# A change to a kernel

A Trainium2 kernel in raw Bass. Each change is traced through the code before it is run; then its result is given, and at the end why.

## The inputs

From the reference program:

~~~python
D_MODEL = 1024
BATCH = 1
SEQ = 256
DEPTH = 1
RWKV_WIDTH = D_MODEL // 2
RWKV_HEAD = 64
RWKV_HEADS = RWKV_WIDTH // RWKV_HEAD
DECAY_RANK = 64
AAA_RANK = 64
GATE_RANK = 128
RWKV_SPLITS = (RWKV_WIDTH, 2 * RWKV_WIDTH, 3 * RWKV_WIDTH,
               3 * RWKV_WIDTH + DECAY_RANK, 3 * RWKV_WIDTH + DECAY_RANK + AAA_RANK)
N_RWKV_COLS = 3 * RWKV_WIDTH + DECAY_RANK + AAA_RANK + GATE_RANK
LNX_EPS = 64e-5
S5_WIDTH = D_MODEL // 2
S5_GROUP = 16
S5_GROUPS = S5_WIDTH // S5_GROUP
S5_STATE = 64
STEP_MIN = 1e-3
STEP_MAX = 1e-1
N_IN_COLS = N_RWKV_COLS + S5_WIDTH + 2 * D_MODEL
D_FF = 256 * ((8 * D_MODEL // 3 + 255) // 256)
CONV_WIDTH = 3
NORM_EPS = 1e-6
DEPTH_2 = 2
CTX_LEN = 256
GRID_W = 64
GLA_HEADS = 4
GLA_KEY = D_MODEL // 2
GLA_VAL = D_MODEL
GLA_DK = GLA_KEY // GLA_HEADS
GLA_DV = GLA_VAL // GLA_HEADS
GLA_GATE_RANK = 16
GLA_TAU = 16.0
GLA_CHUNK = 64
MLA_HEADS = D_MODEL // 128
MLA_Q_RANK = 3 * D_MODEL // 8
MLA_KV_RANK = D_MODEL // 4
MLA_NOPE = 128
def setup_inputs(seed=0):
    out = dict(first_inputs(seed))
    for name, value in second_inputs(seed + 1).items():
        if name != "x":
            out[name + "_2"] = value
    return out
def setup_inputs(seed=0):
    import zlib
    import numpy as np
    out = dict(_drawn_inputs(seed))
    spreads = {}
    factors = {'b_gate': 8.0,
     'rwkv_w2': 8.0,
     'rwkv_lnx_b': 4.528,
     's5_a_re': 8.0,
     's5_b_glu': 8.0,
     'ffn_conv_b': 3.477,
     'ctx_2': 8.0,
     'c_ctx_2': 8.0,
     'b_ada_2': 6.305,
     'b_in_2': 8.0,
     'gla_wa_f_2': 8.0,
     'gla_ba_f_2': 44.443,
     'gla_wa_b_2': 8.0,
     'gla_ba_b_2': 33.67,
     'gla_norm_g_2': 8.0,
     'mla_q_norm_2': 8.0,
     'mla_kv_norm_2': 8.0,
     'mla_wuq_2': 8.0,
     'mla_wukv_2': 6.327,
     'mla_wo_2': 6.447,
     'conv_dw_2': 2.856,
     'conv_db_2': 8.0,
     'conv_ln_g_2': 35.404,
     'conv_ln_b_2': 64.0,
     'ffn_db_2': 8.0}
    for name, (base, spread) in spreads.items():
        noise = np.random.default_rng([zlib.crc32(name.encode()), seed]).standard_normal(out[name].shape)
        drawn = base * np.exp(spread * noise) if base else spread * noise
        out[name] = __import__('jax').numpy.asarray(drawn.astype(out[name].dtype))
    for name, factor in factors.items():
        out[name] = (out[name] * factor).astype(out[name].dtype)
    return out
~~~

## The kernel

This version passes the check below. Parts that the changes do not touch are left out, as marked.

~~~python
from contextlib import ExitStack
import numpy as np
import concourse.bass as bass
from concourse import mybir
P = 128
F32 = mybir.dt.float32
U32 = mybir.dt.uint32
ALU = mybir.AluOpType
ACT = mybir.ActivationFunctionType
AX_X = mybir.AxisListType.X
D = 1024
DT = D // P
TX = 256
# ... lines 14 to 25 left out
FT = FF1 // P
LAYERS = 2
GH, GDK, GDV = 4, 128, 256
# ... lines 29 to 31 left out
ALPHA = (2.0 * LAYERS) ** 0.25
CW = 31
CPAD = (CW - 1) // 2
IN0 = dict(q=0, k=512, v=1024, r=2048, f=3072, b=3088, cq=3104, ckv=3488, kr=3744, ca=3808, cg=4832, gate=5856)
PRS = 3
# ... lines 37 to 43 stand in the diff
ADA_FFN1 = ()
RING = 6
WARM = 12
SLAB = 8
BANKS = 8
ADA = 6 * D // 512
CONDW = 32 + 2 * (ADA - 1)
# ... lines 51 to 66 left out
def shape_tables():
# ... lines 68 to 78 left out
    one = np.concatenate([t[n] for n in ONE_NAMES], 1)
# ... lines 80 to 98 left out
    part = np.zeros((P, P))
    part[[64 * e + s for e in range(2) for s in swapped(64)], np.arange(P)] = 1
    return one, np.concatenate(mats + masks + [rope, twice.astype(np.float32), part.astype(np.float32)], 1)
ONE_NAMES = ["ident", "blk64", "low16 up16", "lowoff id64", "up64 upd64", "strips"]
# ... lines 103 to 106 left out
TWO_TURN = TWO_ROPE + 2 * TX
TWO_COLS = TWO_TURN + 2 * P
# ... lines 109 to 145 left out
PARAMS = param_specs()
# ... lines 147 to 150 left out
        self.tag, self.l, self.up, self.down, self.hn, self.src, self.ready = tag, l, up, down, n // 2, src, ready
        self.z, self.zz, self.u, self.turns, self.down_turns, self.wsum, self.part = z, zz, u, turns, down_turns, wsum, part
# ... lines 153 to 169 left out
        self.hn, self.wsum, self.part, self.seq = hn, wsum, part, seq
    def before(self, key, back=1):
        i = self.seq.index(key) - back
        return self.seq[i] if i >= 0 else None
class Steps:
    def __init__(self, sem, table):
        self.sem, self.table, self.n = sem, table, 0
    def step(self, name=None):
        self.n += 1
        if name is not None:
            self.table[name] = (self.sem, self.n)
        return 1
def build(nc, t_in, out, known):
    table, stream, slab_last, job_of, slab_at = {}, [], {}, {}, {}
    ctx = ExitStack()
    with ctx:
        total = 53200
        sb = ctx.enter_context(nc.sbuf_tensor("sb", [P, total], F32))
        ps = ctx.enter_context(nc.psum_tensor("ps", [P, BANKS, 512], F32))
        sem = lambda n: ctx.enter_context(nc.semaphore(n))
# ... lines 190 to 196 stand in the diff
            return a.rearrange("p a b c -> p (a b c)")
        def flat(a):
            return a.rearrange("p a b -> p (a b)")
        def alloc(*shape):
            n = int(np.prod(shape))
            a = sb[:, top[0]:top[0] + n]
            top[0] += n
            assert top[0] <= total, top[0]
            if len(shape) == 2:
                a = a.rearrange("p (a b) -> p a b", b=shape[1])
            elif len(shape) == 3:
                a = a.rearrange("p (a b c) -> p a b c", b=shape[1], c=shape[2])
            return a
        ring = alloc(RING, SLAB, P)
        par = alloc(len(PARAMS))
        one = alloc(len(ONE_NAMES), P)
        C = {n: one[:, i, :] for i, n in enumerate(ONE_NAMES)}
# ... lines 214 to 216 left out
        mod = alloc(LAYERS, 48, 2)
# ... lines 218 to 220 left out
        coef = alloc(LAYERS * 2, 2 * DT, 2)
        cond = alloc(DT, CONDW)
        base_top = top[0]
        def pc(key, i=0, n=1):
            c = PCOL[(key, i)] if (key, i) in PCOL else PCOL[key + (i,)]
            return par[:, c:c + n]
        pe = act = ve = po = None
        names = dict(loaded, V=vector_steps, A=scalar_steps, G=pool_steps, T=tensor_jobs)
        T, A, V, G = (Steps(x, table) for x in "TAVG")
# ... lines 230 to 233 left out
        def at(step):
            return step_of(step)[1]
# ... lines 236 to 247 left out
        rows1 = alloc(ROWS_1)
# ... lines 249 to 309 left out
        H = alloc(DT, 512)
        b2_mark = top[0]
        two = alloc(TWO_COLS)
# ... lines 313 to 382 left out
        u2 = alloc(FT, 512)
# ... lines 384 to 386 left out
        ffn2 = [Ffn(("f2", l), l, "ffn_wup_2", "ffn_wdown_2", w, H, ("A", ("H", l, 1, DT - 1)), z2_of[l], None, u2,
# ... lines 388 to 394 left out
        after_qk, o_at, rg_at = e_top + GH * 9 * P, e_top + 12288, e_top + 16384
        in_src, in_pairs, out_src, gate_src, out_pairs, conv_src, mix_src, mix_pairs = [], [], [], [], [], [], [], []
        for l, w in enumerate((512, TX)):
# ... lines 398 to 401 left out
            out_src.append(Source(("out", l), w // 2, lambda k: O[:, k, :], O, turns_at(rg_at, w // 2)))
            out_pairs.append(Pairs(w // 2, sums_at(b2_mark + 8960), parts_at(b2_mark + 8960 + 3072, w // 2),
# ... lines 404 to 406 left out
            mix_pairs.append(Pairs(w // 2, sums_at(b2_mark + 8960), parts_at(b2_mark + 8960 + 3072, w // 2),
                                   [("cp", l, m) for m in (2, 4, 6)] + [("wp", l, m) for m in (2, 4, 6)]))
        after_turns = e_top + 7168 + 16 * TX
        glu_pairs = [Pairs(w // 2, [area(a, 3, 4, P) for a in (e_top + 7168 - 4 * P - 3 * 4 * P, e_top - 896)], parts_at(after_turns, w // 2),
                           ([("up2", l, m) for m in range(6)] + [("cqp", l, 0), ("up2", l, 6), ("ckvp", l, 0), ("up2", l, 7)]) if l == 0
# ... lines 412 to 417 stand in the diff
        mo_src = Source(("mo", 0), TX, lambda k: mO[:, k, :], mO, turns_at(mla_at + 4096, TX))
        mo_pairs = Pairs(TX, [area(mla_at + 18432, 3, 4, P), area(mla_at + 8192, 3, 4, P)], parts_at(mla_at + 10240, TX),
# ... lines 420 to 423 left out
        cl_squares = [lnS, lnq[:, 0], lnq[:, 1]] + [sb[:, mla_at + 4096 + i * 512:mla_at + 4608 + i * 512] for i in range(4)] + [gtc[:, DT - 1]]
# ... lines 425 to 430 left out
        def open_job(key, hold=False):
            while jobs[0] % BANKS in held:
                jobs[0] += 1
            b = jobs[0] % BANKS
            jobs[0] += 1
            if hold:
                held.add(b)
            if b in bank_job:
                pe.wait_ge(*step_of(("free", bank_job[b])))
            bank_job[b] = key
            job_of[key] = b
            return ps[:, b, :]
# ... lines 443 to 448 left out
        def slab_done(ins, last):
            if open_slabs and not last:
                s = open_slabs.pop()
                slab_last[s] = ("slab", s)
                ins.then_inc(tensor_jobs, T.step(("slab", s)))
# ... lines 454 to 462 left out
        def tile4(name, l, r0, c):
# ... lines 464 to 468 left out
            first = tile(name, l, r0, c)
# ... lines 470 to 506 left out
        def t_up_blocks(f, m):
            key, hn = f.key(m), f.hn
            src = lambda r, c: lambda k: f.src[:, 4 * r + k, f.cols(c)]
            turn = lambda i: lambda k: f.turns[:, i, k, :]
            a11, a12 = block_row((key, 1), f.up, f.l, 0, 4, m * P)
            b = open_job((key, "b"))[:, 0:hn]
            part_product(b, a11, src(0, 0), True).then_inc(tensor_jobs, T.step(("job", (key, "P1"))))
# ... lines 514 to 519 left out
            part_product(c, sums[0], turn(0), True).then_inc(tensor_jobs, T.step(("job", (key, "P5"))))
            pe.wait_ge(vector_steps, at(("S2", key)))
            pe.wait_ge(scalar_steps, at(("P1", key)))
            part_product(b, sums[1], turn(1), False).then_inc(tensor_jobs, T.step(("job", (key, "P6"))))
            a = open_job((key, "a"))[:, 0:hn]
            part_product(a, a12, src(1, 0), True).then_inc(tensor_jobs, T.step(("job", (key, "a"))))
            pe.wait_ge(vector_steps, at(("S3", key)))
            pe.wait_ge(scalar_steps, at(("P6", key)))
            part_product(b, a21, turn(2), False).then_inc(tensor_jobs, T.step(("job", (key, "P7"))))
            pe.wait_ge(vector_steps, at(("S4", key)))
            pe.wait_ge(scalar_steps, at(("P5", key)))
            part_product(c, sums[2], src(1, 1), False).then_inc(tensor_jobs, T.step(("job", (key, "c"))))
            pe.wait_ge(scalar_steps, at(("P7", key)))
            part_product(b, a22, turn(3), False).then_inc(tensor_jobs, close_job((key, "b")))
# ... lines 534 to 559 left out
        def v_up_parts(f, m):
# ... lines 561 to 570 left out
            ve.tensor_tensor(f.z(e, 0, 1), f.part[:, 2, :], bank((key, "c"))[:, 0:f.hn], ALU.add).then_inc(vector_steps, V.step(("C12", key)))
# ... lines 572 to 580 left out
        def t_pair(g, key, s, name, l, c1, c2, ready=None, first=False, product=part_product):
            hn, x = g.hn, g.seq.index(key) % 2
            src = lambda r, c: lambda k: s.block(r, c, k)
            turn = lambda i: lambda k: s.turns[:, i, k, :]
# ... lines 585 to 588 left out
            product(b, a11, src(0, 0), True).then_inc(tensor_jobs, T.step(("job", (key, "P1"))))
# ... lines 590 to 595 left out
            product(c, sums[0], turn(0), True).then_inc(tensor_jobs, T.step(("job", (key, "P5"))))
            pe.wait_ge(vector_steps, at(("S2", key)))
            pe.wait_ge(scalar_steps, at(("P1", key)))
            product(b, sums[1], turn(1), False).then_inc(tensor_jobs, T.step(("job", (key, "P6"))))
            a = open_job((key, "a"))[:, 0:hn]
            product(a, a12, src(1, 0), True).then_inc(tensor_jobs, T.step(("job", (key, "a"))))
            pe.wait_ge(vector_steps, at(("S3", key)))
            pe.wait_ge(scalar_steps, at(("P6", key)))
            product(b, a21, turn(2), False).then_inc(tensor_jobs, T.step(("job", (key, "P7"))))
            pe.wait_ge(vector_steps, at(("S4", key)))
            pe.wait_ge(scalar_steps, at(("P5", key)))
            product(c, sums[2], src(1, 1), False).then_inc(tensor_jobs, T.step(("job", (key, "c"))))
            pe.wait_ge(scalar_steps, at(("P7", key)))
            product(b, a22, turn(3), False).then_inc(tensor_jobs, close_job((key, "b")))
# ... lines 610 to 624 left out
        def a_pair_part(g, key, i, scale=1.0, bias=None):
# ... lines 626 to 637 left out
        def v_pair_parts(g, key, dst, scale=1.0, view=lambda x: x, then=None):
            for name, m, c, part_, job, bk in (("C11", 0, 0, 0, "a", "a"), ("C22", 1, 1, 1, None, None), ("C12", 0, 1, 2, "c", "c")):
                if job is None:
                    ve.wait_ge(scalar_steps, at(("P7", key)))
                    ve.tensor_tensor(dst(m, c), view(g.part[:, 1, :]), view(g.part[:, 3, :]), ALU.add).then_inc(vector_steps, V.step((name, key)))
                else:
# ... lines 644 to 646 left out
                    if scale == 1.0:
                        ve.tensor_tensor(dst(m, c), view(g.part[:, part_, :]), src, ALU.add).then_inc(vector_steps, V.step((name, key)))
# ... lines 649 to 654 left out
        def t_down_blocks(f, p):
            o, hn = {}, f.hn
            for j, (k0, half) in enumerate(DOWN):
# ... lines 658 to 662 left out
                turn = lambda i: lambda k: f.down_turns[:, i, 4 * j + k, :]
                u = lambda q, c: lambda k: f.u[:, k0 + q * half + k, f.cols(c)]
                by = {"P1": (a11, u(0, 0), None), "P2": (a12, u(1, 0), None), "P6": (sums[1], turn(0), "S2"), "P5": (sums[0], u(0, 1), "S1"),
                      "P3": (sums[2], u(1, 1), "S4"), "P7": (a21, turn(1), "S3"), "P4": (a22, turn(2), None)}
                for n_, bk, x in DOWN_BANKS:
# ... lines 668 to 678 left out
                    elif j == 2 and (x == 1 or n_ in ("P3", "P7")):
                        ins.then_inc(tensor_jobs, T.step(("job", (f.tag, "dn", p, bk))))
# ... lines 681 to 693 left out
                    ve.wait_ge(vector_steps, V.n)
                    ve.tensor_tensor(t[:, 2, i, :], hi[:, x], t[:, 0, i, :], ALU.subtract).then_inc(vector_steps, V.step((f.tag, "down_turns", j)))
# ... lines 696 to 704 stand in the diff
                ve.wait_ge(tensor_jobs, at(("job", key)))
                return bank(key)[:, x * f.hn:(x + 1) * f.hn]
# ... lines 707 to 711 left out
            def block(m, c, a, b, bk):
# ... lines 713 to 715 left out
                if store is not None:
# ... lines 717 to 733 left out
        def project(key, name, l, ms, kt, rhs, n, ready=None):
# ... lines 735 to 743 left out
        def project_halves(jobs_, name, l, ready):
            o = [open_job(key) for key, _ in jobs_]
            w = [[tile(name, l, k * P, c) for _, c in jobs_] for k in range(DT)]
            for c in (1, 0):
                cols = slice(c * TX, (c + 1) * TX)
                for k in range(DT):
                    pe.wait_ge(*step_of(ready(k, c)))
                    for j, (key, _) in enumerate(jobs_):
                        ins = pe.matmul(o[j][:, cols], w[k][j], H[:, k, cols], start=(k == 0), stop=(k == DT - 1), skip_group_check=True)
                        if k == DT - 1 and c == 0:
                            ins.then_inc(tensor_jobs, T.step(("job", key)) if j < len(jobs_) - 1 else close_job(key))
        def project_across(jobs_, name, l, kt, rhs, n, ready):
            o = [open_job(key) for key, _ in jobs_]
            for k in range(kt):
                pe.wait_ge(*step_of(ready(k)))
                for j, (key, ms) in enumerate(jobs_):
# ... lines 760 to 763 left out
                    if k == kt - 1:
                        ins.then_inc(tensor_jobs, T.step(("job", key)) if j < len(jobs_) - 1 else close_job(key))
        def bank(key):
            return ps[:, job_of[key], :]
        def ones_sum(key, src, kt, n, stat="ones"):
# ... lines 769 to 796 left out
        def v_norm(tag, src, dst, gain, resid=None):
# ... lines 798 to 1008 left out
        def t_chain():
            for s, (res, lh, rh, who) in enumerate(CHAIN):
                if s == len(CHAIN) // 2:
                    more_ada()
                for e in range(2):
# ... lines 1014 to 1019 left out
                    for u in range(8):
                        for to in HALVES:
                            by = C["id64"][to, :] if rh is None else mats(e, rh)[to, u, :]
# ... lines 1023 to 1199 left out
        def v_s5a():
# ... lines 1201 to 1270 left out
            for k in range(8):
# ... lines 1272 to 1275 left out
                c0, s0, c1, s1 = rot[:, 0, :, 0:d], rot[:, 1, :, 0:d], rot[:, 0, :, d:2 * d], rot[:, 1, :, d:2 * d]
# ... lines 1277 to 1437 left out
        def a_ffn1():
            act.wait_ge(tensor_jobs, at(("job", ("up", 0))))
            act.wait_ge(vector_steps, at("zf_pads"))
            o = bank(("up", 0)).rearrange("p (a b) -> p a b", b=TX)
            act.copy(zf[0][:, :, 2:TX + 2], o).then_inc(scalar_steps, A.step(("free", ("up", 0))))
# ... lines 1443 to 1513 left out
            table[("cv", m)] = table[("u1", m)]
# ... lines 1515 to 1532 stand in the diff
            pe.wait_ge(scalar_steps, at(("free", ("ada", l))))
            o = open_job(("adt", l))
            for i in range(4):
                ins = pe.matmul(o[:, 2 * ADA * i:2 * ADA * (i + 1)], mrow[:, i * P:(i + 1) * P], C["strips"][:, 0:2 * ADA],
                                start=True, stop=True)
            ins.then_inc(tensor_jobs, close_job(("adt", l)))
        def a_ada(l):
            act.wait_ge(tensor_jobs, at(("job", ("ada_group", l, ADA - 1))))
# ... lines 1541 to 1555 stand in the diff
            cols = slice(c * TX, (c + 1) * TX)
            for k in ks:
                act.activation(H[:, k, cols], X[:, k, cols], ACT.Identity, bias=mod[:, 0, k, c:c + 1],
                               scale=mod[:, 0, DT + k, c:c + 1]).then_inc(scalar_steps, A.step(("Hc", 0, 0, k, c)))
                table[("H", 0, 0, k)] = table[("Hc", 0, 0, k, c)]
        def a_mod(l, part, n, ready):
            act.wait_ge(vector_steps, at(("mod", l)))
            for k in range(DT):
                act.wait_ge(*step_of(ready(k)))
                for c in range(n // TX):
                    act.activation(H[:, k, c * TX:(c + 1) * TX], X[:, k, c * TX:(c + 1) * TX], ACT.Identity,
                                   bias=mod[:, l, 3 * part * DT + k, c:c + 1],
                                   scale=mod[:, l, (3 * part + 1) * DT + k, c:c + 1]).then_inc(scalar_steps, A.step(("H", l, part, k)))
        def hr(n):
            return lambda k: H[:, k, 0:n]
        def t_gla_in(l, n):
# ... lines 1572 to 1588 left out
            for j in range(4):
                t_pair(g, ("vp", l, j), s, "w_in_2", l, IN0["v"] + 2 * j * P, IN0["v"] + (2 * j + 1) * P, product=turned_product)
# ... lines 1591 to 1595 left out
        def a_gla_in(l, n):
            g = in_pairs[l]
            for m in range(2):
                act.wait_ge(tensor_jobs, at(("job", ("k", l, m))))
# ... lines 1600 to 1605 stand in the diff
            act.wait_ge(tensor_jobs, at(("job", (key, "b"))))
            act.activation(kT[:, 3, 0:TX], bank((key, "b"))[:, 0:TX], ACT.Identity, bias=b[1]).then_inc(scalar_steps, A.step(("free", (key, "b"))))
# ... lines 1608 to 1638 left out
        def v_gla_in(l, n):
# ... lines 1640 to 1643 left out
            pair_sums(g, 0)
            if l:
# ... lines 1646 to 1656 stand in the diff
                    ve.tensor_scalar(qT[:, m + 1, 0:TX], bank((key, "b"))[:, 0:TX], pc(("b_in", l, "q"), m + 1), scale,
                                     ALU.add, ALU.mult).then_inc(vector_steps, V.step(("free", (key, "b"))))
# ... lines 1659 to 1664 left out
            if l == 0:
                v_gate2(l, "c")
# ... lines 1667 to 1672 stand in the diff
                ve.wait_ge(vector_steps, V.n)
                cols = slice(2 * j * P, (2 * j + 2) * P)
                ve.tensor_tensor(vt[:, :, cols], vt[:, :, cols], v_bias[:, cols].unsqueeze(1).to_broadcast([P, 4, 2 * P]), ALU.add).then_inc(vector_steps, V.step(("vt", l, j)))
# ... lines 1676 to 1717 left out
            def step(i):
                cols = gate_tmp(ph)[:, i * w:(i + 1) * w]
                if i == 0:
                    both_tables()
                act.wait_ge(scalar_steps, A.n)
                act.activation(cols, cols, ACT.Exp, scale=-1.0).then_inc(scalar_steps, A.step())
                act.wait_ge(scalar_steps, A.n)
                act.activation(cols, cols, ACT.Ln, bias=eps_col[:, 2:3]).then_inc(scalar_steps, A.step(("lsg", l, ph)))
# ... lines 1726 to 1767 left out
                ins.then_inc(tensor_jobs, close_job(("D", l, u, "cs"[w])))
# ... lines 1769 to 1778 left out
                ins.then_inc(tensor_jobs, close_job(("at", l, u, "d")))
# ... lines 1780 to 1795 left out
                    ins.then_inc(tensor_jobs, close_job(("at", l, u, j)))
# ... lines 1797 to 1851 left out
        def t_ctx_D(s):
# ... lines 1853 to 1858 left out
            ins.then_inc(tensor_jobs, close_job(("D", 1, s, "s")))
            o = open_job(("D", 1, s, "t"))
            c0 = P - 32 if d == 0 else 0
            for hd in range(GH):
                ins = pe.matmul(o[:, hd * 32:(hd + 1) * 32], gl[:, d, tt % 2, hd * P:(hd + 1) * P], mrows(d)[:, c0:c0 + 32], start=True, stop=True)
            ins.then_inc(tensor_jobs, close_job(("D", 1, s, "t")))
# ... lines 1865 to 1874 left out
                ins.then_inc(tensor_jobs, close_job(("D", 1, y, "cs"[w])))
# ... lines 1876 to 1880 left out
            ins.then_inc(tensor_jobs, close_job(("at", 1, y, "d")))
# ... lines 1882 to 1897 left out
                ins.then_inc(tensor_jobs, close_job(("at", 1, y, j)))
# ... lines 1899 to 1980 left out
            act.activation(tile_decay[:, s, :], bank(("D", 1, s, "t"))[:, 0:P].rearrange("p (a b) -> p a b", b=32)[:, :, 31 if d == 0 else 0],
                           ACT.Exp, scale=-1.0 / 16).then_inc(scalar_steps, A.step(("free", ("D", 1, s, "t"))))
# ... lines 1983 to 2169 left out
        def p_own_prod(y):
            d, tt = UNITS_1[y][2:4]
            tok = slice(tt * P, (tt + 1) * P)
            if y == 4:
                po.wait_ge(tensor_jobs, at(("job", (("vp", 1, 3), "b"))))
            else:
                po.wait_ge(tensor_jobs, at(("job", ("at", 1, y - 1, 2))))
            for lev in range(LEVELS):
                po.wait_ge(scalar_steps, at(("E", 1, y, lev)))
# ... lines 2179 to 2185 stand in the diff
            if l == 0:
                more_ada(ADA_FILL.get(place, 0))
        def a_fill(l, place):
            for m in R_FILL[l].get(place, ()):
                a_r(l, 512 if l == 0 else TX, m)
        def a_gla_cum(l, u, ph, i, d, tt):
# ... lines 2192 to 2196 left out
            if need_o:
                if u > 0 and needs(l, *list(units(l))[u - 1][0:2])[0]:
# ... lines 2199 to 2268 left out
        def p_gla_prod(l, u, ph, i, d, tt):
            if needs(l, ph, i)[0]:
                tok = slice(tt * P, (tt + 1) * P)
                po.wait_ge(scalar_steps, at(("free", ("k", l, 3))))
                if u > 0 and needs(l, *list(units(l))[u - 1][0:2])[0]:
                    po.wait_ge(tensor_jobs, at(("job", ("at", l, u - 1, 2))))
                for lev in range(LEVELS):
                    po.wait_ge(scalar_steps, at(("E", l, u, lev)))
# ... lines 2277 to 2324 left out
        def v_gla_S(l, u, ph, i, d, tt):
            if needs(l, ph, i)[1]:
# ... lines 2327 to 2333 left out
                nxt = ("c", 1) if (ph, i) == ("c", 0) else (("x", 0) if (ph, i) == ("c", 1) else ("x", 1))
# ... lines 2335 to 2375 left out
            project(("r", l, m), "w_in_2", l, [IN0["r"] + m * P], DT, hr(n), n)
        def a_r(l, n, m):
# ... lines 2378 to 2383 stand in the diff
            for hd in range(GH):
                pe.wait_ge(scalar_steps, at(("osq", l, hd)))
# ... lines 2386 to 2412 left out
        def a_branch_0(l, n):
# ... lines 2414 to 2417 left out
            for key in g.seq:
                kind, _, m = key
# ... lines 2420 to 2443 left out
        def v_branch_0(l, n):
            g, hn = out_pairs[l], n // 2
            for i, key in enumerate(g.seq):
# ... lines 2447 to 2449 left out
                kind, _, m = key
# ... lines 2451 to 2474 left out
        def a_branch(l, n, b, gbuf, first=0):
# ... lines 2476 to 2485 left out
        def a_branch_1(l, n):
            g, hn, late = mo_pairs, n // 2, None
            for key in g.seq:
                kind, _, m = key
# ... lines 2490 to 2507 left out
        def v_branch_1(l, n, done):
            g, hn = mo_pairs, n // 2
            ve.wait_ge(tensor_jobs, at(("job", ("mo", l, MH - 1))))
            for i, key in enumerate(g.seq):
                kind, _, m = key
# ... lines 2513 to 2617 left out
        def t_kr(l):
            o = open_job(("kr", l))
            turn = two[:, TWO_TURN:TWO_TURN + P]
            pe.matmul(o, turn[64:128, :], lr[64:128, :], start=True, stop=True).then_inc(tensor_jobs, close_job(("kr", l)))
        def t_mla_in_first(l, n):
            g, s = glu_pairs[l], gate_src[l]
            for key in g.seq:
                kind, _, m = key
# ... lines 2626 to 2755 left out
        def rope(x, turned, key, name=None):
# ... lines 2757 to 2896 left out
        def a_mla_exp(l, n, hd, qt, k0):
# ... lines 2898 to 2902 left out
            act.activation(pr[s][:, k0:512], bank(("sc", l, hd, qt))[:, k0:512], ACT.Exp, bias=smx[:, s, 1:2], scale=MLA_SCALE,
                                  accum_out=smx[:, s, 2:3]).then_inc(scalar_steps, A.step(("ex", l, hd, qt)))
# ... lines 2905 to 3105 left out
        def t_branch_c_first(l, n):
            for key in cg_pairs.seq:
                kind, _, m = key
# ... lines 3109 to 3268 left out
        def a_ln_close_halves(tag, nxt, ks):
# ... lines 3270 to 3283 left out
            def modulate(k, c):
                act.wait_ge(vector_steps, at((tag, "nrm", k, c)))
                act.activation(H[:, k, half(c)], X[:, k, half(c)], ACT.Identity, bias=a[:, DT + k, c:c + 1],
                               scale=a[:, k, c:c + 1]).then_inc(scalar_steps, A.step(("Hc", *nxt, k, c)))
# ... lines 3288 to 3323 left out
        def a_ln_close(tag, n, nxt, ks=range(DT)):
# ... lines 3325 to 3334 left out
            if nxt is None:
                for k in range(DT):
                    act.wait_ge(vector_steps, at((tag, "nrm", k)))
                    act.activation(X[:, k, 0:n], X[:, k, 0:n], ACT.Identity, bias=pc(("ln2_b", LAYERS - 1), k),
                                   scale=pc(("ln2_g", LAYERS - 1), k)).then_inc(scalar_steps, A.step((tag, "out", k)))
                return
            a = coef[:, 2 * nxt[0] + nxt[1]]
            for k in range(DT):
                act.wait_ge(vector_steps, at((tag, "nrm", k)))
                for c in range(n // TX):
                    cols = slice(c * TX, (c + 1) * TX)
# ... lines 3346 to 3358 stand in the diff
            paired = jobname == "wo2"
# ... lines 3360 to 3370 stand in the diff
                def resid(e, c):
                    ve.wait_ge(vector_steps, V.n)
                    x = X[:, m + e, c * hn:(c + 1) * hn]
                    ve.scalar_tensor_tensor(out=x, in0=gct[:, e, c * hn:(c + 1) * hn], scalar=mod[:, l, gate * DT + m + e, col(c):col(c) + 1],
                                            in1=x, op0=ALU.mult, op1=ALU.add).then_inc(vector_steps, V.step())
                v_pair_parts(g, key, lambda e, c: gct[:, e, c * hn:(c + 1) * hn], then=resid)
                if first_done is not None:
# ... lines 3378 to 3380 left out
                ve.scalar_tensor_tensor(out=x, in0=bank((key, "b"))[:, 0:hn], scalar=mod[:, l, gate * DT + m + 1, 0:1],
# ... lines 3382 to 3398 left out
            def block_resid(m, c):
# ... lines 3400 to 3403 left out
                ve.scalar_tensor_tensor(out=x, in0=f.part[:, 2, :], scalar=gain_, in1=x, op0=ALU.mult, op1=ALU.add).then_inc(vector_steps, V.step())
# ... lines 3405 to 3461 left out
            if n == 512:
                sum_squares(range(1, DT - 2))
                if paired:
                    def first():
# ... lines 3466 to 3519 left out
        def v_late_affine(tag, n, gain, beta, nxt):
            for k in range(DT):
                ve.wait_ge(scalar_steps, at(("H", *nxt, k)))
                v_affine(tag, Xk, n, gain, beta, k)
        def v_affine(tag, buf, n, gain, beta, k):
            ve.wait_ge(vector_steps, at((tag, "nrm", k)))
            ve.tensor_scalar(buf(k)[:, 0:n], buf(k)[:, 0:n], pc(gain, k), pc(beta, k), ALU.mult, ALU.add).then_inc(vector_steps, V.step((tag, "out", k)))
# ... lines 3527 to 3534 stand in the diff
            for m in (2, 4, 6):
                t_pair(mix_pairs[l], ("wp", l, m), mix_src[l], "w_out_2", l, m * P, (m + 1) * P, first=(m == 2))
                if m == PIVOT:
                    t_ln_pivot(("l1", l), n)
        def v_resid(l, n, jobname, gate, m):
            ve.wait_ge(tensor_jobs, at(("job", (jobname, l, m))))
            for c in range(n // TX):
                ve.scalar_tensor_tensor(out=X[:, m, c * TX:(c + 1) * TX], in0=bank((jobname, l, m))[:, c * TX:(c + 1) * TX],
                                                scalar=mod[:, l, gate * DT + m, c:c + 1], in1=X[:, m, c * TX:(c + 1) * TX],
# ... lines 3544 to 3573 left out
        def a_ffn2(l, n):
# ... lines 3575 to 3589 left out
            else:
                for m in range(FT):
                    a_up2(l, n, m)
                    if l == 0 and m == ADA_OUT_2:
                        a_ada(1)
# ... lines 3595 to 3600 stand in the diff
                act.wait_ge(vector_steps, at(("u2", l, m - 2)))
            for g in range(2):
# ... lines 3603 to 3610 left out
        def a_center2(l, n, m):
            e, c = m % 2, n // TX
            if m >= 2:
                act.wait_ge(vector_steps, at(("u2", l, m - 2)))
            act.wait_ge(vector_steps, at(("C12", ffn2[l].key(m))))
            act.wait_ge(scalar_steps, at(("free", (ffn2[l].key(m), "b"))))
# ... lines 3617 to 3619 left out
        def a_silu2(l, n, m):
            act.wait_ge(vector_steps, at(("cz", l, m)))
            act.activation(zb2[m % 2][:, 0, 0:n], zb2[m % 2][:, 0, 0:n], ACT.Silu).then_inc(scalar_steps, A.step(("si", l, m)))
# ... lines 3623 to 3661 left out
        def v_conv2(l, n, m):
# ... lines 3663 to 3670 left out
            table[(("f2", l), "cz", m)] = table[("cz", l, m)]
        def v_mul2(l, n, m):
            ve.wait_ge(scalar_steps, at(("si", l, m)))
# ... lines 3674 to 3680 stand in the diff
            nonlocal pe
            pe = tensor
# ... lines 3683 to 3741 left out
        def _(scalar):
# ... lines 3743 to 3746 left out
            act.wait_ge(loaded["par"], at("loaded_par"))
# ... lines 3748 to 3796 left out
        def _(vector):
# ... lines 3798 to 3804 left out
            ve.wait_ge(loaded["par"], at("loaded_par"))
            ve.wait_ge(loaded["x0"], at("loaded_x0"))
            ve.wait_ge(loaded["x1"], at("loaded_x1"))
# ... lines 3808 to 3863 left out
        def _(gpsimd):
            nonlocal po
            po = gpsimd
            po.wait_ge(loaded["par"], at("loaded_par"))
            po.dma_start(flat(cond), t_in["cond"]).then_inc(loaded["cond"], 16)
            po.dma_start(flat_of(s5b), t_in["s5b"]).then_inc(loaded["s5"], 16)
            po.dma_start(flat_of(s5c), t_in["s5c"]).then_inc(loaded["s5"], 16)
            po.wait_ge(vector_steps, at(("free", ("ys", 3))))
            po.dma_start(rows1, t_in["rows1"]).then_inc(loaded["rows1"], 16)
            po.wait_ge(vector_steps, at("rwkv_done"))
            po.dma_start(X[:, :, TX:512], t_in["ctx"]).then_inc(loaded["ctx"], 16)
            po.wait_ge(vector_steps, at(("b2_free", 0)))
            for l in range(LAYERS):
                if l:
                    po.wait_ge(vector_steps, at(("b2_free", l)))
                po.dma_start(rowsl, t_in["rowsl"][l]).then_inc(loaded["rowsl%d" % l], 16)
# ... lines 3880 to 3891 stand in the diff
                sp.dma_start(xT[:, 4 * e:4 * e + 4, :], t_in["x"][:, 4 * e:4 * e + 4, :]).then_inc(loaded["x%d" % e], 16)
            sp.dma_start(par, t_in["par"]).then_inc(loaded["par"], 16)
            n_slabs = (len(stream) + SLAB - 1) // SLAB
            for s in range(n_slabs):
                if s >= RING:
                    sp.wait_ge(tensor_jobs, at(slab_last[s - RING]))
                sp.dma_start(ring[:, s % RING, :, :], t_in["w"][s]).then_inc(slab_loaded[s % RING], 16)
                if s == 2:
                    sp.dma_start(one, t_in["one"]).then_inc(loaded["one"], 16)
            for a, b in ((0, 4), (4, 6), (6, DT)):
                sp.wait_ge(scalar_steps, at((("l2", LAYERS - 1), "out", b - 1)))
# ... lines 3903 to 3905 left out
def _layout(inputs, stream):
# ... lines 3907 to 3911 left out
    cond = np.zeros((P, DT, CONDW), f)
    cond[:, :, 2 * ADA - 2:2 * ADA] = np.stack([a["c_2"][0], a["c_ctx_2"]], 1).reshape(DT, P, 2).transpose(1, 0, 2)
    m["cond"] = cond.reshape(P, CONDW * DT)
    one, two = shape_tables()
    m["one"], m["two"] = one.reshape(P, len(ONE_NAMES), P), two
    par = np.zeros((P, len(PARAMS)), f)
    flat = {}
    for i, (key, name, l, ch) in enumerate(PARAMS):
# ... lines 3920 to 3923 left out
        par[keep, i] = v[[ch[p] for p in keep]]
# ... lines 3925 to 3927 left out
    rows1 = np.zeros((P, ROWS_1), f)
# ... lines 3929 to 3932 left out
    for n in ("b", "c"):
        t = np.zeros((2, S5_TILES, P, 32), f)
        for r, part in enumerate(("re", "im")):
            w = a[f"s5_{n}_{part}"][0]
            if n == "c":
                w = w.transpose(0, 2, 1)
            w = w.reshape(S5_TILES, 2, 64, 16)
            for e in range(2):
                t[r, :, e * 64:(e + 1) * 64, e * 16:(e + 1) * 16] = w[:, e]
        m["s5" + n] = np.ascontiguousarray(t.transpose(2, 0, 1, 3)).reshape(P, -1)
    rowsl = np.zeros((LAYERS, P, 512), f)
    rowsl[:, 0:16] = a["gla_wa_f_2"]
    rowsl[:, 32:48] = a["gla_wa_b_2"]
    rowsl[:, 16] = a["gla_ba_f_2"]
# ... lines 3947 to 3952 stand in the diff
        if t is None:
            continue
# ... lines 3955 to 3959 left out
            dst[:, keep] = src[r0:r0 + P, [SPECIAL[c][p] for p in keep]]
        else:
# ... lines 3962 to 3968 stand in the diff
    shapes = dict(_SHAPES, w=(n_slabs, P, SLAB, P))
    t_in = {n: nc.dram_tensor(f"in_{n}", s, F32, kind="ExternalInput").ap() for n, s in shapes.items()}
    out = nc.dram_tensor("out_xt", (P, DT, TX), F32, kind="ExternalOutput").ap()
    stream, table = build(nc, t_in, out, known)
    return nc, stream, table
def kernel(**inputs):
# ... lines 3975 to 3977 left out
    _, stream, table = make(new, {}, 1024)
    nc, stream, _ = make(new, table, len(stream) // SLAB)
# ... lines 3980 to 3983 left out
~~~

## The check

Each version is built for the chip and then run in the instruction-level simulator with its race detector on. The run must end, and the outputs must be finite and agree with the reference within bounds. A version can fail by a data race, a semaphore race, a deadlock, NaN or inf, wrong values, a read of memory that it has not written, or a refusal by the build. The simulator fills memory that was never written with NaN and refuses most reads of bytes that still belong to an earlier tile. The race detector takes semaphore waits and drains, with what follows from them, as order. Queue order serves between TensorE's matmuls and transposes, except in the row-tile case below; on another engine it does not order a compute instruction's write after an earlier compute instruction's read, whatever the distance. It also counts as data races, when nothing orders them, two engines on one PSUM bank and 32-partition quadrant, reads included; two matmuls from different row tiles of one tiling mode into one bank and quadrant; and two Pool instructions in which different Q7 cores both read or both write the same 16 partitions, the cores being counted from each operand's start partition. A wait on an engine's compute instruction covers its earlier compute instructions. Most reads of SBUF or PSUM bytes last written under another tensor's name are refused, padding included.

## Change 1, to the kernel above

~~~diff
--- before.py
+++ after.py
@@ -37,7 +37,11 @@
 GATES_AHEAD = 3
 ADA_OUT = 17
 ADA_OUT_2 = 2
-ADA_HEADS = (2, 5)
+ADA_HEADS = (3,)
+ADA_COLUMNS = list(range(16, 32)) + list(range(16))
+ADA_EARLY = 16
+ADA_BY_PE = [list(range(6 * D // 512)), list(range(8, 6 * D // 512))]
+ROW_BUFS = (3, 4)
 BLOCKED = ('f1', 'l0', 'l1')
 DOWN = [(0, 4), (8, 4), (16, 3)]
 DOWN_BANKS = [("P1", "A", 0), ("P2", "A", 1), ("P6", "B", 0), ("P5", "B", 1), ("P3", "C", 0), ("P7", "D", 0), ("P4", "E", 0)]
@@ -190,7 +194,8 @@
         vector_steps, scalar_steps, pool_steps = sem("vector_steps"), sem("scalar_steps"), sem("pool_steps")
         tensor_jobs = sem("tensor_jobs")
         slab_loaded = [sem(f"slab_loaded{i}") for i in range(RING)]
-        loaded = {n: sem("loaded_" + n) for n in ("x0", "x1", "par", "one", "rows1", "s5", "two0", "two1", "rowsl0", "rowsl1", "cond", "ctx")}
+        loaded = {n: sem("loaded_" + n) for n in ("x0", "x1", "par", "one", "rows1", "s5", "two0", "two1", "rowsl0", "rowsl1", "cond", "ctx", "crow0", "crow1")}
+        column_loaded = [sem(f"column_loaded{i}") for i in range(4)]
         out_stored = sem("out_stored")
         top = [0]
         def flat_of(a):
@@ -412,6 +417,11 @@
                            else [("cqp", l, 0)] + [("up2", l, m) for m in range(2, DT)])
                      for l, w in enumerate((512, TX))]
         gate_pair = [area(e_top + 2048 + i * 1024, 1, 2, 512)[:, 0] for i in range(2)]
+        flat_area = lambda at_, *shape: sb[:, at_:at_ + int(np.prod(shape))].rearrange("p (a b) -> p a b", b=shape[1])
+        ffn_at = b2_mark + FT * 512
+        cond_rows = [flat_area(rg_at, 1, D), flat_area(ffn_at, 2, D)]
+        column_bufs = [flat_area(rg_at + D, 3, D), flat_area(base_top, 4, D)]
+        product_out = sb[:, ffn_at + 2 * D:ffn_at + 3 * D]
         mla_at = b2_mark + 8960
         head_gates = [gtm, gtmp]
         head_src = Source(("gate1", 0), TX, lambda k: H[:, k, :], H, turns_at(mla_at, TX))
@@ -696,9 +706,17 @@
         def v_down_parts(f, p, dst, store=None, first_done=None):
             if p == 0:
                 down_sums(f, 1)
+            by_columns = f.tag == ("f2", 0)
+            if by_columns and p in (1, 2):
+                v_columns(2)
             for q in (3 * p + 2, 3 * p + 3):
                 if q < 12:
                     down_sums(f, q)
+                if by_columns and q == 3 * p + 2:
+                    v_columns(3)
+            if by_columns and p == 3:
+                v_columns_bias(0, 16, 2)
+                f.columns_done()
             got = {n_: ((f.tag, "dn", p, bk), x) for n_, bk, x in DOWN_BANKS}
             def ps_of(n_):
                 key, x = got[n_]
@@ -1515,18 +1533,20 @@
         def t_ada(l, j):
             if (l, j) == (0, 0):
                 pe.wait_ge(scalar_steps, at("cond"))
-            o = open_job(("ada", l), hold=True) if j == 0 else ps[:, job_of[("ada", l)], :]
+            first = j == ADA_BY_PE[l][0]
+            o = open_job(("ada", l), hold=True) if first else ps[:, job_of[("ada", l)], :]
             c0 = 2 * (ADA - 1 - j)
             for k in range(DT):
                 w = tile4("w_ada_2", l, k * P, j * 512)
                 q = 32 * (k % 4)
-                ins = pe.matmul(o[q:q + 32, :], cond[:, k, c0:c0 + 32], w, start=(j == 0 and k < 4), stop=(j == ADA - 1 and k >= 4),
+                ins = pe.matmul(o[q:q + 32, :], cond[:, k, c0:c0 + 32], w, start=(first and k < 4), stop=(j == ADA - 1 and k >= 4),
                                 skip_group_check=True)
             ins.then_inc(tensor_jobs, close_job(("ada_group", l, j)))
         ada_done = [0]
         def more_ada(n=1):
             for _ in range(n):
-                t_ada(ada_done[0] // ADA, ada_done[0] % ADA)
+                l, j = [(l, j) for l in range(LAYERS) for j in ADA_BY_PE[l]][ada_done[0]]
+                t_ada(l, j)
                 ada_done[0] += 1
         def t_ada_tr(l):
             held.discard(job_of[("ada", l)])
@@ -1541,15 +1561,58 @@
             act.copy(mrow, bank(("ada", l))).then_inc(scalar_steps, A.step(("free", ("ada", l))))
         def v_ada_tr(l):
             ve.wait_ge(tensor_jobs, at(("job", ("adt", l))))
+            j0 = ADA_BY_PE[l][0]
             for i in range(4):
-                m_ = mod[:, l].rearrange("p (j i) c -> p j i c", i=4)[:, :, i, :]
-                b = pc(("b_ada", l), 0, 48).rearrange("p (j i) -> p j i", i=4)[:, :, i:i + 1].to_broadcast([P, ADA, 2])
-                ve.tensor_tensor(m_, bank(("adt", l))[:, 2 * ADA * i:2 * ADA * (i + 1)].rearrange("p (j c) -> p j c", c=2), b,
+                m_ = mod[:, l].rearrange("p (j i) c -> p j i c", i=4)[:, j0:, i, :]
+                b = pc(("b_ada", l), 0, 48).rearrange("p (j i) -> p j i", i=4)[:, j0:, i:i + 1].to_broadcast([P, ADA - j0, 2])
+                ve.tensor_tensor(m_, bank(("adt", l))[:, 2 * ADA * i:2 * ADA * (i + 1)].rearrange("p (j c) -> p j c", c=2)[:, j0:], b,
                                  ALU.add).then_inc(vector_steps, V.step(("free", ("adt", l))))
             ve.wait_ge(vector_steps, V.n)
-            for part in range(2):
+            for part in range(l, 2):
                 a0 = (3 * part + 1) * DT
                 ve.tensor_scalar(mod[:, l, a0:a0 + DT, :], mod[:, l, a0:a0 + DT, :], 1.0, None, ALU.add).then_inc(vector_steps, V.step(("mod", l)))
+        def column_buf(i):
+            e = int(i >= ADA_EARLY)
+            q = i - e * ADA_EARLY
+            b = q % ROW_BUFS[e]
+            return e, b, q // ROW_BUFS[e] + (len(range(b, ADA_EARLY, ROW_BUFS[0])) if e else 0)
+        def p_columns(e):
+            first = e * ADA_EARLY
+            for i in range(first, ADA_EARLY if e == 0 else len(ADA_COLUMNS)):
+                _, b, _ = column_buf(i)
+                if i - first >= ROW_BUFS[e]:
+                    po.wait_ge(vector_steps, at(("column", i - ROW_BUFS[e])))
+                po.dma_start(column_bufs[e][:, b, :], t_in["wa"][i]).then_inc(column_loaded[b], 16)
+        def p_cond_rows(e):
+            for c in range(1 + e):
+                po.dma_start(cond_rows[e][:, c, :], t_in["crow"][c]).then_inc(loaded["crow%d" % e], 16)
+        def a_cond_rows(e):
+            act.wait_ge(loaded["crow%d" % e], at("loaded_crow%d" % e))
+            for c in range(1 + e):
+                act.activation(cond_rows[e][:, c, :], cond_rows[e][:, c, :], ACT.Silu).then_inc(scalar_steps, A.step(("crow", e)))
+        column_next = [0]
+        def v_columns(n):
+            for i in range(column_next[0], column_next[0] + n):
+                e, b, turn = column_buf(i)
+                a, w = ADA_COLUMNS[i], column_bufs[e][:, b, :]
+                ve.wait_ge(scalar_steps, at(("crow", e)))
+                ve.wait_ge(column_loaded[b], 16 * (turn + 1))
+                if e:
+                    if i > ADA_EARLY:
+                        ve.wait_ge(vector_steps, at(("product", i - 1)))
+                    ve.scalar_tensor_tensor(out=product_out, in0=w, scalar=1.0, in1=cond_rows[e][:, 1, :], op0=ALU.mult, op1=ALU.mult,
+                                            accum_out=mod[:, 1, a, 1:2]).then_inc(vector_steps, V.step(("product", i)))
+                    ve.wait_ge(vector_steps, at(("product", i)))
+                ve.scalar_tensor_tensor(out=w, in0=w, scalar=1.0, in1=cond_rows[e][:, 0, :], op0=ALU.mult, op1=ALU.mult,
+                                        accum_out=mod[:, 1, a, 0:1]).then_inc(vector_steps, V.step(("column", i)))
+            column_next[0] += n
+        def v_columns_bias(a0, a1, c):
+            ve.wait_ge(vector_steps, V.n)
+            ve.tensor_tensor(mod[:, 1, a0:a1, 0:c], mod[:, 1, a0:a1, 0:c], pc(("b_ada", 1), a0, a1 - a0).unsqueeze(2).to_broadcast([P, a1 - a0, c]),
+                             ALU.add).then_inc(vector_steps, V.step())
+            if a0 == 0:
+                ve.wait_ge(vector_steps, V.n)
+                ve.tensor_scalar(mod[:, 1, DT:2 * DT, :], mod[:, 1, DT:2 * DT, :], 1.0, None, ALU.add).then_inc(vector_steps, V.step())
         def a_mod_half(c, ks):
             act.wait_ge(vector_steps, at(("mod", 0)))
             act.wait_ge(loaded["ctx"], at("loaded_ctx"))
@@ -1600,6 +1663,8 @@
                 if m == 0:
                     act.wait_ge(vector_steps, at(("b2_free", l)))
                 act.activation(kT[:, m, :], bank(("k", l, m)), ACT.Identity, bias=pc(("b_in", l, "k"), m)).then_inc(scalar_steps, A.step(("free", ("k", l, m))))
+            if l == 0:
+                a_cond_rows(0)
             key, b = ("kp", l, 2), [pc(("b_in", l, "k"), m) for m in (2, 3)]
             for i, bias in enumerate((b[0], None, b[0], b[1])):
                 a_pair_part(g, key, i, bias=bias)
@@ -1646,11 +1711,14 @@
                 v_late_affine(("l2", l - 1), TX, ("ln2_g", l - 1), ("ln2_b", l - 1), (l, 0))
             pair_sums(g, 1)
             v_pair_parts(g, ("kp", l, 2), lambda m, c: kT[:, 2 + m, c * TX:(c + 1) * TX])
+            if l == 0:
+                v_columns(3)
             i = 1
             for m in range(0, 4, 2):
                 if n == 512:
                     i += 1
                     pair_sums(g, i)
+                    v_columns(3)
                     key = ("qp", l, m)
                     v_pair_parts(g, key, lambda e, c: qT[:, m + e, c * TX:(c + 1) * TX], scale=scale)
                     ve.wait_ge(tensor_jobs, at(("job", (key, "b"))))
@@ -1667,6 +1735,10 @@
             ve.wait_ge(*step_of("loaded_rowsl%d" % l))
             for j in range(4):
                 pair_sums(g, i + 1 + j)
+                if l == 0:
+                    v_columns((1, 2, 2, 2)[j])
+                    if j == 3:
+                        v_columns_bias(16, 32, 1)
                 key = ("vp", l, j)
                 v_pair_parts(g, key, lambda m, c: vt[:, 2 * c:2 * c + 2, (2 * j + m) * P:(2 * j + m + 1) * P], view=token_pairs)
                 ve.wait_ge(scalar_steps, at(("free", (key, "b"))))
@@ -2179,7 +2251,7 @@
                 po.tensor_tensor(halves(QK[:, :, lev, :], lev, d), halves(kT[:, :, tok], lev, d), halves(E[:, :, lev, :], lev, d),
                                  ALU.mult).then_inc(pool_steps, G.step(("Kp", 1, y, lev)))
         R_FILL = [{"start": (0,), 0: (1,), 1: (2,), 2: (3,), 3: (4,), 4: (5,), 5: (6,), 6: (7,)}, {"start": (0,), 0: (1,), 2: (2, 3), 4: (4,), 5: (5,), 6: (6,), 7: (7,)}]
-        ADA_FILL = {"start": 2, 1: 1, 2: 1, 3: 1, 4: 1, 5: 1, 6: 1}
+        ADA_FILL = {"start": 2}
         def t_fill(l, place):
             for m in R_FILL[l].get(place, ()):
                 t_r(l, 512 if l == 0 else TX, m)
@@ -2378,6 +2450,8 @@
             act.wait_ge(tensor_jobs, at(("job", ("r", l, m))))
             if m == 4:
                 act.wait_ge(vector_steps, at(("gl", l, "x")))
+            if (l, m) == (0, 0):
+                act.wait_ge(vector_steps, at(("column", ADA_EARLY - 1)))
             act.activation(rg[:, m, 0:n], bank(("r", l, m))[:, 0:n], ACT.Silu, bias=pc(("b_in", l, "r"), m)).then_inc(scalar_steps, A.step(("free", ("r", l, m))))
         def t_gla_out(l, n):
             t_gate(l, n, 0, 0 if l else 1)
@@ -3346,13 +3420,15 @@
                     act.activation(H[:, k, cols], X[:, k, cols], ACT.Identity, bias=a[:, DT + k, c:c + 1],
                                    scale=a[:, k, c:c + 1]).then_inc(scalar_steps, A.step(("H", *nxt, k)))
         def v_coef(l, part, gain, beta):
+            w = 1 if (l, part) == (1, 1) else 2
             a = coef[:, 2 * l + part]
-            up = mod[:, l, (3 * part + 1) * DT:(3 * part + 2) * DT, :]
-            by = lambda key: pc(key, 0, DT).unsqueeze(2).to_broadcast([P, DT, 2])
-            ve.tensor_tensor(a[:, 0:DT, :], up, by(gain), ALU.mult).then_inc(vector_steps, V.step())
-            ve.tensor_tensor(a[:, DT:2 * DT, :], up, by(beta), ALU.mult).then_inc(vector_steps, V.step())
-            ve.wait_ge(vector_steps, V.n)
-            ve.tensor_tensor(a[:, DT:2 * DT, :], a[:, DT:2 * DT, :], mod[:, l, 3 * part * DT:(3 * part + 1) * DT, :], ALU.add).then_inc(vector_steps, V.step(("coef", l, part)))
+            up = mod[:, l, (3 * part + 1) * DT:(3 * part + 2) * DT, 0:w]
+            by = lambda key: pc(key, 0, DT).unsqueeze(2).to_broadcast([P, DT, w])
+            ve.wait_ge(vector_steps, V.n)
+            ve.tensor_tensor(a[:, 0:DT, 0:w], up, by(gain), ALU.mult).then_inc(vector_steps, V.step())
+            ve.tensor_tensor(a[:, DT:2 * DT, 0:w], up, by(beta), ALU.mult).then_inc(vector_steps, V.step())
+            ve.wait_ge(vector_steps, V.n)
+            ve.tensor_tensor(a[:, DT:2 * DT, 0:w], a[:, DT:2 * DT, 0:w], mod[:, l, 3 * part * DT:(3 * part + 1) * DT, 0:w], ALU.add).then_inc(vector_steps, V.step(("coef", l, part)))
         def part_of(gate):
             return gate // 3
         def v_ln_close(l, n, jobname, gate, tag, gain, beta, nxt):
@@ -3360,11 +3436,15 @@
             if paired:
                 g, hn = mix_pairs[l], n // 2
                 v_turns(mix_src[l])
-            if nxt is not None:
+            def next_coef():
                 v_coef(*nxt, gain, beta)
                 ve.wait_ge(vector_steps, V.n)
                 for key in (gain, beta):
                     ve.tensor_scalar(pc(key, 0, DT), pc(key, 0, DT), ALPHA, None, ALU.mult).then_inc(vector_steps, V.step())
+            if nxt == (1, 0):
+                ffn2[0].columns_done = next_coef
+            elif nxt is not None:
+                next_coef()
             def out_pair(m, first_done=None):
                 key = ("wp", l, m)
                 col = lambda c: c if n == 512 else 0
@@ -3527,8 +3607,6 @@
         def Xk(k):
             return X[:, k, :]
         def t_wout(l, n):
-            if l == 0:
-                more_ada()
             for m in range(2):
                 project(("wo2", l, m), "w_out_2", l, [m * P], DT, lambda k: Y[:, k, 0:n], n,
                         ready=(lambda k: ("Y", l, 2, k)) if m == 0 else None)
@@ -3595,6 +3673,8 @@
                     if m >= 1:
                         a_silu2(l, n, m - 1)
             a_silu2(l, n, FT - 1)
+            if l == 0:
+                a_cond_rows(1)
         def a_up2(l, n, m):
             e, c = m % 2, n // TX
             if m >= 2:
@@ -3674,7 +3754,7 @@
             ve.wait_ge(vector_steps, V.n)
             ve.tensor_tensor(u2[:, m, 0:n], zb2[m % 2][:, 0, 0:n], zb2[m % 2][:, 1, 0:n], ALU.mult).then_inc(vector_steps, V.step(("u2", l, m)))
         for n_, s_ in loaded.items():
-            known_val = {"s5": 32, "rowsl0": 32, "rowsl1": 32, "cond": 16}.get(n_, 16)
+            known_val = {"s5": 32, "rowsl0": 32, "rowsl1": 32, "cond": 16, "crow1": 32}.get(n_, 16)
             table["loaded_" + n_] = (n_, known_val)
         @block.tensor
         def _(tensor):
@@ -3880,12 +3960,18 @@
                 po.dma_start(v_bias, t_in["v_bias"][l]).then_inc(loaded["rowsl%d" % l], 16)
                 po.dma_start(two, t_in["two"]).then_inc(loaded["two%d" % l], 16)
                 if l == 0:
+                    p_cond_rows(0)
+                    p_columns(0)
                     for u, unit_ in enumerate(units(l)):
                         p_gla_prod(l, u, *unit_)
                 else:
                     for y in range(4, 8):
                         p_own_prod(y)
                 p_pads(l)
+                if l == 0:
+                    po.wait_ge(vector_steps, at(("u2", 0, FT - 1)))
+                    p_cond_rows(1)
+                    p_columns(1)
         @block.sync
         def _(sp):
             for e in range(2):
@@ -3947,6 +4033,8 @@
     rowsl[:, 48] = a["gla_ba_b_2"]
     m["rowsl"] = rowsl
     m["v_bias"] = np.ascontiguousarray(np.broadcast_to(a["b_in_2"][:, None, IN0["v"]:IN0["v"] + 1024], (LAYERS, P, 1024)))
+    m["crow"] = np.ascontiguousarray(np.broadcast_to(np.stack([a["c_2"][0], a["c_ctx_2"]])[:, None, :], (2, P, D)))
+    m["wa"] = np.ascontiguousarray(a["w_ada_2"][1].T.reshape(-1, P, D)[ADA_COLUMNS])
     n_slabs = len(stream) // SLAB
     w = np.zeros((n_slabs, P, SLAB, P), f)
     for i, t in enumerate(stream):
@@ -3962,7 +4050,7 @@
             dst[:] = src[r0:r0 + P, c:c + P]
     m["w"] = w
     return m
-_SHAPES = dict(x=(P, DT, TX), ctx=(P, DT, TX), cond=(P, CONDW * DT), one=(P, len(ONE_NAMES), P), two=(P, TWO_COLS), par=(P, len(PARAMS)),
+_SHAPES = dict(wa=(len(ADA_COLUMNS), P, D), crow=(2, P, D), x=(P, DT, TX), ctx=(P, DT, TX), cond=(P, CONDW * DT), one=(P, len(ONE_NAMES), P), two=(P, TWO_COLS), par=(P, len(PARAMS)),
                rows1=(P, ROWS_1), s5b=(P, 2 * S5_TILES * 32), s5c=(P, 2 * S5_TILES * 32), rowsl=(LAYERS, P, 512), v_bias=(LAYERS, P, 1024))
 def make(new, known, n_slabs):
     nc = new()
~~~

### Trace

1. Hunks in order.
 - Constants: `ADA_HEADS` shrinks; `ADA_COLUMNS`, `ADA_EARLY = 16`, `ADA_BY_PE`, `ROW_BUFS = (3, 4)` are new.
 - Semaphores: `crow0`, `crow1` and four `column_loaded`.
 - SBUF views: `cond_rows`, `column_bufs`, `product_out` over existing areas (`rg_at`, `ffn_at`, `base_top`).
 - `v_down_parts`: `v_columns(2)`, `v_columns(3)`, bias and `columns_done` for `("f2", 0)`.
 - `t_ada`, `more_ada`, `v_ada_tr`: TensorE does only groups 8..11 of layer 1.
 - New functions `column_buf`, `p_columns`, `p_cond_rows`, `a_cond_rows`, `v_columns`, `v_columns_bias`.
 - `a_gla_in`, `v_gla_in`: early Silu row and 16 early columns. `ADA_FILL` is cut; `a_r` gets a wait.
 - `v_coef`: width `w`, an extra wait. `v_ln_close`: coefficients deferred for nxt (1, 0). `t_wout` loses `more_ada`.
 - `a_ffn2`: `a_cond_rows(1)`. `known_val`: crow1 is 32. Pool queue: new DMAs. Host: `crow`, `wa`, shapes.

2. Count of the `more_ada` calls. ADA = 6*1024/512 = 12. The old total was 24; the new list holds 12 + 4 = 16. Removed calls: six from `ADA_FILL`, one in `t_wout`, one from `ADA_HEADS`, eight in all. 24 - 8 = 16. The exact places of the other calls are left out, but the total agrees.

3. TensorE groups for layer 1. First j is 8, so `c0 = 2 * (ADA - 1 - j)` = 6 and the slice is 6:38 of 54 columns. The two real columns stand at 22 and 23, so output rows are 16 and 17, which is 2j. `start` is set for k < 4 at j = 8, one per quadrant q = 0, 32, 64, 96. The Trainium skill's PSUM page says such a matmul clears the bits of its bank and quadrant and overwrites, so later groups accumulate on a defined base. Rows 0..15 are zero products, hence finite. `v_ada_tr(1)` takes `[:, j0:, i, :]`, columns 32..47, and adds 1 on `range(1, 2)`, columns 32..39. This closes.

4. Are columns 0..31 of layer 1 all made? `ADA_COLUMNS` is 16..31 and then 0..15. Early ones write only `mod[:, 1, a, 0:1]`, with bias on 0:1. The matching coefficient read in `v_coef` for (1, 1) uses `w = 1`, and the printed layer-1 uses after attention have n = TX, c = 0. The late ones fill both c. The +1 on columns 8..15 is in `v_columns_bias` under `a0 == 0`. This closes.

5. Count of early columns in `v_gla_in(0)`: 3 after `kp`, 3 for each of m = 0 and 2, then 1 + 2 + 2 + 2. The sum is 3 + 6 + 7 = 16. The late ones in `v_down_parts`: `v_columns(3)` once per p for p = 0..3 (q = 2, 5, 8, 11, all below 12) and `v_columns(2)` at p = 1, 2. The sum is 12 + 4 = 16, and the last call precedes `v_columns_bias(0, 16, 2)` at p = 3. This closes.

6. Early buffers by hand. `column_buf(0)` is (0, 0, 0): wait `column_loaded[0] >= 16`. Middle trip i = 7: b = 1, turn 2, wait 48; loads on b = 1 so far are i = 1, 4, 7, giving 48. Last i = 15: b = 0, turn 5, wait 96; loads 0, 3, 6, 9, 12, 15 give 96. Each reload waits for `("column", i - 3)`, so only one DMA per semaphore is in flight and a count of 16*(turn+1) means everything landed. The DMA page of the Trainium skill says only the full increment shows the data has landed; the waits ask for exactly that.

7. Reuse of the `rg` area. The row takes 1024 and the three buffers 3072, together 4096, the 8*512 floats of `rg`. The first `rg` write in layer 0 now waits for `("column", ADA_EARLY - 1)`, and Vector has by then finished its earlier steps. The row's Silu waits `loaded_crow0` = 16, one DMA. For crow1 two DMAs give 32 and `known_val` says 32. These close.

8. Late buffers: do the turn numbers continue the semaphore counts? The line is `q // ROW_BUFS[e] + (len(range(b, ADA_EARLY, ROW_BUFS[0])) if e else 0)`.
 - i = 16: q = 0, b = 0; range(0, 16, 3) has 6 members, so turn is 6 and the wait 112. Loads: 6 early + 1 late = 7, giving 112. Met.
 - i = 17: b = 1; range(1, 16, 3) has 5 members, wait 96. Loads 5 + 1 = 6, giving 96. Met.
 - i = 18: b = 2; range(2, 16, 3) has 5 members, wait 96. Met.
 - i = 19: q = 3, b = 3; range(3, 16, 3) = 3, 6, 9, 12, 15 has 5 members, so turn is 5 and the wait is 96.

9. What reaches `column_loaded[3]`? Early loads use `b = q % 3`, so never 3. Late loads with `b = q % 4 == 3` are i = 19, 23, 27, 31, four DMAs of 16, at most 64. The only printed increment is `then_inc(column_loaded[b], 16)` in `p_columns`. Could all four be issued, and would they suffice? i = 23 is issued only after `("column", 19)`, which is the step Vector cannot reach. The semaphore stands at 16 against a wait for 96, and even 64 would fall short.

10. Consequence. `v_columns(3)` at p = 0 handles i = 16, 17, 18. At p = 1 the first call `v_columns(2)` handles i = 19 and 20, and Vector stops at `ve.wait_ge(column_loaded[b], 16 * (turn + 1))`. Pool's queue can refill for i = 20, 21 and 22, since columns 16..18 are done, and then waits for `("column", 19)`. Every later engine step that needs the down product's Vector parts waits too, and the final output DMA never gets its `("l2", 1)` step. No schedule avoids this.

11. Remaining places. `column_bufs[1]` at `base_top` takes 4096 floats; the Pool wait on `("u2", 0, FT - 1)` precedes the loads. Which buffers lie there and at `ffn_at` + 0..3071 is in left-out lines, so overlap with something still live cannot be settled. In `v_columns` the late path waits for `("product", i)` before overwriting `w`, which orders the read of `w` before the write. `product_out` is written again only after the previous product. `v_coef` gained a wait on `V.n`, which orders its reads of `mod` after the bias add and the +1. `columns_done` is assigned in `v_ln_close` before the printed use at p = 3, as far as the call order is visible. Both inputs of each new Vector instruction are in SBUF starting at partition 0, so they share a quadrant.

12. Weighing. The certain fault is the wait for 96 on `column_loaded[3]`, which only ever receives 16. It lies in layer 0's second FFN, before any output. A race from the hidden layout would be only possible, and nothing printed shows one. The early half and the TensorE half trace clean. The forecast is that the run stops with Vector waiting for ever at column 19.

Verdict before the run: it deadlocks (chance of passing: 2 in 100).

### Result

The version deadlocked.

~~~text
DeadlockException: Deadlock detected!
simulate(): machine quiescent with 52 timeline(s) still parked — deadlock:
  core 0 I-14950: parked on SemWait { wait: SyncWait { sync_type: semaphore, id: 100, ant_name: Some("vector_steps"), wait_mode: sem_ge_imm, wait_value: Some(2458), wait_reg: None }, receive_overhead_ns: 8 }
  core 0 I-21183: parked on SemWait { wait: SyncWait { sync_type: semaphore, id: 127, ant_name: Some("column_loaded3"), wait_mode: sem_ge_imm, wait_value: Some(96), wait_reg: None }, receive_overhead_ns: 11 }
  core 0 I-24415: parked on SemWait { wait: SyncWait { sync_type: semaphore, id: 100, ant_name: Some("vector_steps"), wait_mode: sem_ge_imm, wait_value: Some(2389), wait_reg: None }, receive_overhead_ns: 8 }
[cut]
~~~

## Trying a fix

Steps 8 to 10 found this fault: the wait for 96 on "column_loaded3" is column 19's. Of the Vector-step waits, 2389 is likely Pool's on column 19; the list is cut. A repair can leave early loads out of buffer 3's count only, which `column_buf` decides.

~~~diff
--- before.py
+++ after.py
@@ -1576,5 +1576,5 @@
             q = i - e * ADA_EARLY
             b = q % ROW_BUFS[e]
-            return e, b, q // ROW_BUFS[e] + (len(range(b, ADA_EARLY, ROW_BUFS[0])) if e else 0)
+            return e, b, q // ROW_BUFS[e] + (len(range(b, ADA_EARLY, ROW_BUFS[0])) if e and b < ROW_BUFS[0] else 0)
         def p_columns(e):
             first = e * ADA_EARLY
~~~

Columns 19, 23, 27 and 31 now wait for 16, 32, 48 and 64, exactly what their loads give. Buffers 0 to 2 keep their 6, 5 and 5 early loads in the count, and no space or step number changes. The risk is what the deadlock hid: the late buffers at `base_top` and `ffn_at` may overlap live data in left-out lines, and the deferred coefficients have not yet run. Nothing printed shows such a fault, so passing is likelier than not. Chance of passing: 77 in 100.

The patched version passed the check.

The run confirms that the build and the simulator's check accept the corrected waits, the areas at `base_top` and `ffn_at`, and the deferred coefficients; the patched version was not run on a chip. The patch cures the fault: it adds no wait and gives up no overlap and no part of the change. The printed lines show no other place with this slip, since `p_columns` discards the turn.

## Why change 1 failed

A wait for at least a count can end only if the increments that reach that semaphore add up to at least that count, so the base of a reused buffer must be no more than the number of loads that its own semaphore received before. The rule comes from the wait itself, and the Trainium skill's page on debugging hangs lists unsatisfiable semaphore waits as a cause. Before the change there were no column loads and no `column_loaded` semaphores. A chip would hang too, because the code gives it the same unreachable semaphore value.

The trace in hindsight. The forecast was right, and by the true cause. Steps 8 and 9 decided it, and step 10 placed the stop; these hold. Step 2 rested on left-out call sites for its total, step 7 on the unprinted allocation of `rg`, step 4 partly on unprinted uses of `mod`, and step 11 left the overlap at `ffn_at` and `base_top` open. The pass of the patched version settles these doubts for the simulator.

To carry over. When buffers with per-buffer DMA semaphores are reused by a second phase with more buffers, recount for each semaphore, the added one above all, how many loads the first phase really put on it, and compare that with the wait's base.
